# A change to a kernel

A Trainium2 kernel in raw Bass. Each change is traced through the code before it is run; then its result is given, and at the end why.

## The inputs

From the reference program:

~~~python
D_MODEL = 1024
BATCH = 1
SEQ = 256
DEPTH = 2
DEC_BATCH = 1
DEC_SEQ = 1024
PAST_LEN = 256
GRID_W = 64
EPS = 1e-6
ADA_CHUNKS = 6
DN_HEADS = 4
DN_DK = 128
DN_DV = 128
DN_CONV = 3
DN_CHUNK = 64
QK_WIDTH = DN_HEADS * DN_DK
V_WIDTH = DN_HEADS * DN_DV
POOL_WINDOWS = (2, 4, 8, 16)
POOL_GROUPS = 4
POOL_WIDTH = D_MODEL // 2
POOL_GW = POOL_WIDTH // POOL_GROUPS
OFF_Z = 2 * QK_WIDTH + V_WIDTH
OFF_AB = OFF_Z + V_WIDTH
OFF_POOL = OFF_AB + 4 * DN_HEADS
MIX0_IN = OFF_POOL + POOL_WIDTH
HY_WIDTH = D_MODEL
HY_ORDER = 2
HY_SHORT = 3
HY_EMB = 33
HY_BANDS = (HY_EMB - 1) // 2
HY_FFN = 64
HY_MAX_DECAY = math.log(1e-2) / 0.3
HY_MIN_DECAY = math.log(1e-2) / 1.5
FFN_HIDDEN = 2816
FFN_CONV = 3
kernel_name = 'hybrid_deltanet_pool_hyena_diffusion_step'
~~~

The reference program's inputs, by name, type and shape:

~~~text
x_prompt: float32 [1, 256, 1024]
x_sample: float32 [1, 1024, 1024]
state_l0_fwd: float32 [1, 4, 128, 128]
state_l0_bwd: float32 [1, 4, 128, 128]
c: float32 [1, 1024]
c_ctx: float32 [1024]
l0_ada_w: float32 [1024, 6144]
l0_ada_b: float32 [6144]
l0_norm1: float32 [1024]
l0_w_in: float32 [1024, 2576]
l0_dn_conv_w: float32 [3, 1536]
l0_dn_a_log: float32 [2, 4]
l0_dn_dt_bias: float32 [2, 4]
l0_dn_norm_w: float32 [128]
l0_pool_w: float32 [4, 128, 128]
l0_pool_scale: float32 [512]
l0_w_out: float32 [1024, 1024]
l0_norm2: float32 [1024]
l0_ffn_up: float32 [1024, 5632]
l0_ffn_conv_w: float32 [3, 3, 2816]
l0_ffn_conv_b: float32 [2816]
l0_ffn_down: float32 [2816, 1024]
l1_ada_w: float32 [1024, 6144]
l1_ada_b: float32 [6144]
l1_norm1: float32 [1024]
l1_w_in: float32 [1024, 3072]
l1_hy_short_w: float32 [3, 3072]
l1_hy_short_b: float32 [3072]
l1_hy_w1: float32 [33, 64]
l1_hy_b1: float32 [64]
l1_hy_w2: float32 [64, 64]
l1_hy_b2: float32 [64]
l1_hy_w3: float32 [64, 64]
l1_hy_b3: float32 [64]
l1_hy_w4: float32 [64, 4096]
l1_hy_freq: float32 [64]
l1_hy_bias: float32 [2, 1024]
l1_w_out: float32 [1024, 1024]
l1_norm2: float32 [1024]
l1_ffn_up: float32 [1024, 5632]
l1_ffn_conv_w: float32 [3, 3, 2816]
l1_ffn_conv_b: float32 [2816]
l1_ffn_down: float32 [2816, 1024]
final_norm: float32 [1024]
~~~

## The kernel

This version passes the check below. Parts that the changes do not touch are left out, as marked.

~~~python
import math
from contextlib import ExitStack
import concourse.bass as bass
import numpy as np
from concourse import mybir
F32 = mybir.dt.float32
F32R = mybir.dt.float32r
ALU = mybir.AluOpType
ACT = mybir.ActivationFunctionType
AX = mybir.AxisListType
P = 128
D = 1024
KD = D // P
NS, NP_ = 1024, 256
N = NS + NP_
# ... lines 16 to 46 left out
def constants():
    i = np.arange(P)
    r, c = i[:, None], i[None, :]
    sq = np.zeros((P, 8, P))
# ... lines 51 to 55 left out
    sq[:, 5] = np.where(c >= r, 0, -BIG)
    sq[:, 6] = np.where(c > r, 0, BIG)
    sq[:, 7] = np.where(c <= r, 0, -BIG)
# ... lines 59 to 63 left out
    inv = np.zeros((4, N))
    for g, w in enumerate(WINDOWS):
        for a, n, _ in GROUPS:
            t = np.arange(n)
            inv[g, a:a + n] = 1.0 / (np.clip(t + w - w // 2, 0, n) - np.clip(t - w // 2, 0, n))
    out = {"k_squares": sq.reshape(P, -1), "k_level": level.reshape(P, -1), "k_inv": inv}
# ... lines 70 to 116 left out
class Steps:
    def __init__(self, sem, names, rounds=1, before=0):
        self.sem, self.names, self.rounds, self.before = sem, list(names), rounds, before
        self.index = {s: i for i, s in enumerate(self.names)}
        assert len(self.index) == len(self.names)
        self.made = 0
    def at(self, step, round_=0):
        return self.before + round_ * len(self.names) + self.index[step] + 1
    def end(self):
        return self.before + self.rounds * len(self.names)
    def did(self, step, round_=0):
        self.made += 1
        assert self.before + self.made == self.at(step, round_), (self.names, step, round_, self.made)
        return self.sem, 1
def build(nc, A, OUT):
    with ExitStack() as ctx:
# ... lines 133 to 137 left out
        class Region:
            def __init__(self, a, b):
                self.a, self.b = a, b
            def take(self, *shape, dtype=F32):
                n = math.prod(shape)
                self.a = -(-self.a // 8) * 8
                assert self.a + n <= self.b, (self.a, n, self.b)
                pieces.append(nc.alloc_sbuf_tensor_at(f"piece{len(pieces)}", [P, n], dtype, offset=BASE + 4 * self.a))
                v = pieces[-1][:, :]
                self.a += n
                if len(shape) == 2:
                    v = v.rearrange("p (a b) -> p a b", b=shape[1])
                if len(shape) == 3:
                    v = v.rearrange("p (a b c) -> p a b c", b=shape[1], c=shape[2])
                return v
            def half(self, *shape):
                v = self.take(*shape, dtype=F32R)
                return v, v.bitcast(F32)
        XT_AT, HT_AT = 0, KD * N
        FIX_AT = HT_AT + 2 * KD * NH
        W_AT = FIX_AT + 1400
        XT = Region(XT_AT, HT_AT).take(KD, N)
        hr = Region(HT_AT, FIX_AT)
        (HHW, HHW32), (HLW, HLW32) = hr.half(KD, NH), hr.half(KD, NH)
        HH, HH32, HL = HHW[:, :, 0:N], HHW32[:, :, 0:N], HLW[:, :, 0:N]
        fix = Region(FIX_AT, W_AT)
# ... lines 164 to 180 left out
        def steps(name, names, rounds=1):
            handle, before = used.get(name) or (sem(name), 0)
            s = Steps(handle, names, rounds, before)
            used[name] = handle, s.end()
            return s
        landings = {}
        class Landing:
            def __init__(self, name, count):
                self.sem, self.before = landings.get(name) or (sem(name), 0)
                landings[name] = self.sem, self.before + 16 * count
            def at(self, k):
                return self.sem, self.before + 16 * k
        def ended(eng, *which):
            for s in which:
# ... lines 195 to 197 left out
            def add(f):
                progs[engine].append(f)
                return f
            return add
        w = Region(W_AT, ARENA)
# ... lines 203 to 209 left out
        CW = Region(ARENA - 256, ARENA).take(KD, P // 4)
# ... lines 211 to 259 left out
        def load_x(r, slots, pairs):
# ... lines 261 to 265 left out
            ac = steps("ac_x", ["square", "hi"], NT)
            def bank(t):
                return pairs[t % len(pairs)]
            def fetch(eng, t):
                if t >= slots:
                    eng.wait_ge(pe.sem, pe.at("hi", t - slots))
                    eng.wait_ge(ac.sem, ac.at("square", t - slots))
# ... lines 273 to 283 left out
            def low_channels(eng, t):
                eng.wait_ge(pe.sem, pe.at("lo", t))
                eng.tensor_copy(XT[:, 0:4, t * P:(t + 1) * P], PS[:, bank(t), :].rearrange("p (k t) -> p k t", t=P)).then_inc(*ve.did("lo", t))
                eng.wait_ge(ac.sem, ac.at("square", t))
                eng.tensor_reduce(SS[:, t:t + 1], SQX[t % 2], AX.X, ALU.add).then_inc(*ve.did("sum", t))
            def high_channels(eng, t):
# ... lines 290 to 292 left out
                eng.activation(SQX[t % 2], XR[t % slots], ACT.Square).then_inc(*ac.did("square", t))
                eng.wait_ge(pe.sem, pe.at("hi", t))
                eng.activation(XT[:, 4:8, t * P:(t + 1) * P], PS[:, bank(t) + 1, :].rearrange("p (k t) -> p k t", t=P), ACT.Copy).then_inc(*ac.did("hi", t))
            return [pe, ve, ac], fetch, turn, low_channels, high_channels
        w, h = Region(W_AT + 1024, W_AT + 8 * N), Region(HT_AT, HT_AT + KD * N)
# ... lines 298 to 300 left out
        w = Region(HT_AT + KD * N, FIX_AT)
        SS = Region(FIX_AT - N - 16, FIX_AT - N).take(NT)
# ... lines 303 to 308 left out
        veM = steps("ve_mod", ["mod", "plus", "scale", "last"])
# ... lines 310 to 346 left out
        def _(ve):
# ... lines 348 to 358 left out
            ve.tensor_tensor(MOD[:, 0, 0:16], PS[:, 4, 0:32].rearrange("p (m j) -> p m j", j=2), bcast(vec("l0_ada_b", 0, 16), 2), ALU.add)\
                .then_inc(*veM.did("mod"))
            ve.wait_ge(veM.sem, veM.at("mod"))
            ve.tensor_scalar(SCALE_A[:, 0], MOD[:, 0, 8:16, :], 1.0, None, ALU.add).then_inc(*veM.did("plus"))
            ve.wait_ge(veM.sem, veM.at("plus"))
            ve.tensor_tensor(SCALE_A[:, 0], SCALE_A[:, 0], bcast(vec("l0_norm1", 0, 8), 2), ALU.mult).then_inc(*veM.did("scale"))
            ve.tensor_copy(SCALE_A[:, 4], bcast(vec("final_norm", 0, 8), 2)).then_inc(*veM.did("last"))
# ... lines 366 to 383 stand in the diff
                names += [f"lo_s{k - 1}", f"lo_p{k - 1}"] if k - 1 in LO_ON_VE else []
            ve2 = steps("ve_norm", names)
            po_tiles = [k for k in range(KD) if k not in LO_ON_VE]
            po = steps("po_norm", [f"lo{k}" for k in po_tiles])
            def wait_lo(eng, k):
                eng.wait_ge(*((ve2.sem, ve2.at(f"lo_p{k}")) if k in LO_ON_VE else (po.sem, po.at(f"lo{k}"))))
# ... lines 390 to 396 stand in the diff
                eng.wait_ge(ve.sem, ve.at("diag"))
# ... lines 398 to 412 stand in the diff
                early["ac"](eng)
                for k in range(KD):
                    eng.wait_ge(ve2.sem, ve2.at(f"p{k}"))
                    for (a, n, j), g in zip(GROUPS, "sp"):
                        dst = (HH[:, k] if k in LO_ON_VE else T[k % 4])[:, a:a + n]
                        eng.activation(dst, T[k % 4][:, a:a + n], ACT.Identity, bias=shift(k, j)).then_inc(*ac3.did(f"{g}{k}"))
                    if k not in LO_ON_VE:
                        eng.wait_ge(ac3.sem, ac3.at(f"p{k}"))
# ... lines 421 to 426 stand in the diff
                eng.tensor_tensor(DIAG, over(ident, NT), bcast(SS, P), ALU.mult).then_inc(*ve.did("diag"))
                eng.wait_ge(pe.sem, pe.at("spread"))
                for k in range(KD + 1):
                    if k < KD:
                        if k >= 4:
                            wait_lo(eng, k - 4)
                        for (a, n, j), g in zip(GROUPS, "sp"):
                            eng.scalar_tensor_tensor(T[k % 4][:, a:a + n], XT[:, k, a:a + n], SCALE_A[:, which, k, j:j + 1], RS[:, a:a + n],
                                                     ALU.mult, ALU.mult).then_inc(*ve2.did(f"{g}{k}"))
                    if k - 1 in LO_ON_VE:
                        eng.wait_ge(ac3.sem, ac3.at(f"p{k - 1}"))
                        for (a, n, j), g in zip(GROUPS, "sp"):
                            eng.scalar_tensor_tensor(HL[:, k - 1, a:a + n], T[(k - 1) % 4][:, a:a + n], shift(k - 1, j), HH32[:, k - 1, a:a + n],
# ... lines 440 to 450 stand in the diff
                    eng.tensor_tensor(HL[:, k, :], T[k % 4], HH32[:, k, :], ALU.subtract).then_inc(*po.did(f"lo{k}"))
            return [pe, poS, ac, ac2, ac3, ve, ve2, po], wait_lo
        def first_norm(prev, shift, early):
            T = [Region(W_AT + i * N, W_AT + (i + 1) * N).take(N) for i in range(4)]
            DIAG = Region(FIX_AT - N, FIX_AT).take(NT, P)
# ... lines 456 to 459 left out
            ve = steps("ve_norm_first", ["inv", "diag"])
# ... lines 461 to 470 left out
            def _(eng):
                eng.wait_ge(ve.sem, ve.at("diag"))
# ... lines 473 to 476 left out
            def _(eng):
                ended(eng, *prev)
                eng.activation(SS, SS, ACT.Sqrt, scale=1.0 / D, bias=eps).then_inc(*ac2.did("root"))
                early["ac"](eng)
                for k in range(KD):
                    eng.wait_ge(ve2.sem, ve2.at(f"p{k}"))
                    for (a, n, j), g in zip(GROUPS, "sp"):
                        dst = (HH[:, k] if k in LO_ON_VE else T[k % 4])[:, a:a + n]
                        eng.activation(dst, T[k % 4][:, a:a + n], ACT.Identity, bias=shift(k, j)).then_inc(*ac3.did(f"{g}{k}"))
# ... lines 486 to 489 left out
            def _(eng):
                eng.wait_ge(ac2.sem, ac2.at("root"))
                ended(eng, *prev)
                eng.reciprocal(SS, SS).then_inc(*ve.did("inv"))
                eng.wait_ge(ve.sem, ve.at("inv"))
                eng.tensor_tensor(DIAG, over(ident, NT), bcast(SS, P), ALU.mult).then_inc(*ve.did("diag"))
                eng.wait_ge(pe.sem, pe.end())
                for k in range(KD + 1):
                    if k < KD:
                        if k >= 4:
                            wait_lo(eng, k - 4)
                        for (a, n, j), g in zip(GROUPS, "sp"):
                            eng.scalar_tensor_tensor(T[k % 4][:, a:a + n], XT[:, k, a:a + n], SCALE_A[:, 0, k, j:j + 1], RS[:, a:a + n],
                                                     ALU.mult, ALU.mult).then_inc(*ve2.did(f"{g}{k}"))
                    if k - 1 in LO_ON_VE:
                        eng.wait_ge(ac3.sem, ac3.at(f"p{k - 1}"))
                        for (a, n, j), g in zip(GROUPS, "sp"):
                            eng.scalar_tensor_tensor(HL[:, k - 1, a:a + n], T[(k - 1) % 4][:, a:a + n], shift(k - 1, j), HH32[:, k - 1, a:a + n],
                                                     ALU.add, ALU.subtract).then_inc(*ve2.did(f"lo_{g}{k - 1}"))
            @program("po")
            def _(eng):
                early["po"](eng)
# ... lines 512 to 517 left out
        class Rows:
            def __init__(self):
                self.pe = steps("pe_out_rows", [f"row{k}" for k in range(6)])
                self.after_tile = lambda eng, i: None
        spill = nc.dram_tensor("x_spill", (P, KD, N), F32, kind="Internal").ap()
        def weight_ring(region, count, raws=2, slots=None, name="w", first=None):
            RAW, HI, LO = slots or ([region.take(1024) for _ in range(raws)], [region.half(1024) for _ in range(2)], [region.half(1024) for _ in range(2)])
            class Ring:
# ... lines 526 to 536 left out
                def view(self, slot, shape):
                    return slot[:, 0:shape[0] * shape[1]].rearrange("p (a b) -> p a b", b=shape[1])
# ... lines 539 to 558 left out
        def product(eng, bank, weights, halves_of, first, last, chunks=CHUNKS):
# ... lines 560 to 565 left out
        def mod(layer, part):
            return lambda k, j: MOD[:, layer, 8 * part + k, j:j + 1]
        def mixer_even(before_norm, prev, h_ready, early):
            x_r = Region(XT_AT, HT_AT)
            PO, KT = x_r.take(HEADS, N), x_r.take(HEADS, N)
            r = Region(W_AT, ARENA - 256)
            QT, VT = r.take(HEADS, N), r.take(HEADS, N)
            late_at = r.a
            late = Region(r.a, r.a + 8712)
            ring_at = Region(r.a, r.a + 6144)
# ... lines 576 to 583 left out
            OT = Region(XT_AT, HT_AT).take(HEADS, N)
            top = Region(W_AT, W_AT + 2 * HEADS * N)
# ... lines 586 to 588 left out
            SQ = VT[:, 2, :]
            RBS = [VT[:, 1 if n in (1, 3, 5) else 3, :] for n in range(2 * HEADS)]
# ... lines 591 to 603 left out
            BW = [Region(W_AT + 5248 + 2048 * i, W_AT + 5248 + 2048 * (i + 1)).take(KD, 256) for i in range(2)]
            BR = [Region(W_AT + 9344 + 256 * i, W_AT + 9344 + 256 * (i + 1)).take(256) for i in range(2)]
# ... lines 606 to 635 left out
            def modulation(eng):
                eng.wait_ge(peBt.sem, peBt.end())
                for layer, lo, hi, at in ((0, 4 * NA, 48, 0), (1, 0, 4, (48 - 4 * NA) // 4)):
                    for odd in range(2):
# ... lines 640 to 643 left out
                        eng.tensor_tensor(out, two, bias, ALU.add).then_inc(*veB.did(f"mod{layer}{odd}"))
# ... lines 645 to 655 left out
            peN, veN = steps("pe_l2", ["s", "p"], N_L2), steps("ve_l2", ["inv", "mul"], N_L2)
            acN, acR = steps("ac_l2", ["sq"], N_L2), steps("ac_l2r", ["s", "p"], N_L2)
            s_spill = sem("x_spilled0")
            s_small, s_mask, s_inv = sem("mix0_small_landed"), sem("masks_landed"), sem("inv_landed")
            early.update(ac=lambda eng: [ring.hi(eng, i) for i in range(2)], po=lambda eng: [ring.lo(eng, i) for i in range(2)])
# ... lines 661 to 682 left out
            def _(eng):
                for i, (kind, g, at) in enumerate(tiles):
# ... lines 685 to 688 left out
                    if i == 1:
# ... lines 690 to 692 left out
                        eng.dma_start(spill, XT).then_inc(s_spill, 16)
                        fetch_half(eng, 2)
                        ended(eng, *prev)
# ... lines 696 to 731 left out
            def _(eng):
                for i in range(n_t):
# ... lines 734 to 738 left out
                    for k in range(KD):
                        if i == 0:
                            h_ready(eng, k)
                        if 0 <= n < N_L2 and k == KD // 2:
                            eng.wait_ge(acN.sem, acN.at("sq", n))
# ... lines 744 to 747 left out
                            for a in (0, 512):
                                m = eng.matmul(PSF[:, SUM + a:SUM + a + 512], ones, SQ[:, a:a + 512], start=True, stop=True)
                            m.then_inc(*peN.did("s", n))
                        if 0 <= n < N_L2 and k == KD - 1:
                            eng.wait_ge(acR.sem, acR.at("s", n))
                            eng.matmul(PSF[:, SUM:SUM + NP_], ones, SQ[:, NS:N], start=True, stop=True).then_inc(*peN.did("p", n))
# ... lines 754 to 784 left out
            def _(eng):
                for i, (kind, g, _) in enumerate(tiles):
# ... lines 787 to 793 left out
                    if 0 <= i - 7 < N_L2:
                        eng.wait_ge(peN.sem, peN.at("s", i - 7))
                        RB, before = RBS[i - 7], i - 8 if i == 14 else i - 9
                        if before >= 0:
                            eng.wait_ge(veN.sem, veN.at("mul", before))
# ... lines 799 to 834 left out
                    if 0 <= i - 6 < N_L2:
# ... lines 836 to 838 left out
                        eng.activation(SQ, t[:, gg, :], ACT.Square).then_inc(*acN.did("sq", i - 6))
# ... lines 840 to 846 left out
            def _(eng):
# ... lines 848 to 875 left out
                for i in range(12):
# ... lines 877 to 879 left out
                    if 0 <= i - 3 < N_L2:
                        RB, (t, gg, scale) = RBS[i - 3], norm_tiles[i - 3]
                        eng.wait_ge(acR.sem, acR.at("p", i - 3))
                        eng.reciprocal(RB, RB).then_inc(*veN.did("inv", i - 3))
                        eng.wait_ge(veN.sem, veN.at("inv", i - 3))
# ... lines 885 to 1209 left out
            def _(eng):
# ... lines 1211 to 1213 left out
                eng.dma_start(XT[:, HEADS:KD], spill[:, HEADS:KD]).then_inc(s_spill, 16)
                eng.wait_ge(poH.sem, poH.end())
                eng.dma_start(XT[:, 0:HEADS], spill[:, 0:HEADS]).then_inc(s_zb, 16)
# ... lines 1217 to 1219 left out
            def _(eng):
# ... lines 1221 to 1229 left out
                def squares(i):
                    eng.wait_ge(acH.sem, acH.at("sq", i))
# ... lines 1232 to 1234 left out
                def spread(q):
                    i, b = PIECES[q]
                    eng.wait_ge(veH.sem, veH.at(f"diag{i}"))
# ... lines 1238 to 1270 left out
            def _(eng):
                ended(eng, *part3)
                for i in range(HEADS):
                    if i >= 2:
                        eng.wait_ge(peH.sem, peH.at("t", i - 2))
                    eng.activation(SQ2[i % 2], OT[:, i, :], ACT.Square).then_inc(*acH.did("sq", i))
# ... lines 1277 to 1286 left out
            def _(eng):
                ended(eng, *part3)
                eng.wait_ge(s_zb, 32)
                for i in range(HEADS):
                    eng.wait_ge(acH.sem, acH.at("sq", i))
                    eng.scalar_tensor_tensor(OT[:, i, :], OT[:, i, :], vec("l0_dn_norm_w"), ZT[:, i, :], ALU.mult, ALU.mult).then_inc(*veH.did(f"gate{i}"))
                eng.wait_ge(acHr.sem, acHr.end())
                eng.reciprocal(SS, SS).then_inc(*veH.did("inv"))
                eng.wait_ge(veH.sem, veH.at("inv"))
                def diagonal(i):
                    if i >= 2:
                        eng.wait_ge(peHb.sem, peHb.at("b", 3 * (i - 2) + 2))
                    eng.tensor_tensor(DIAG[i % 2], over(ident, NT), bcast(SS[:, NT * i:NT * (i + 1)], P), ALU.mult).then_inc(*veH.did(f"diag{i}"))
# ... lines 1300 to 1313 left out
                for i, m in enumerate(OUT_ORDER):
# ... lines 1315 to 1317 left out
                    for a, n, j in GROUPS:
                        at = 1536 * (i % 2) + a
                        eng.scalar_tensor_tensor(XT[:, m, a:a + n], PSF[:, at:at + n], MOD[:, 0, 16 + m, j:j + 1],
                                                 XT[:, m, a:a + n], ALU.mult, ALU.add).then_inc(*veP.did("sp"[j], i))
# ... lines 1322 to 1332 left out
            def x_ready(eng, k):
                eng.wait_ge(veP.sem, veP.at("p", OUT_ORDER.index(k)))
            return x_ready, OUT_ORDER, part3 + part4, part4 + [ring_out.pe, ring_out.ac, ring_out.po, veP], out_rows, ring_out, veP
        def out_ring(first_at):
            even, odd = Region(W_AT + LATE + OUT_EVEN, ARENA), Region(W_AT + LATE + OUT_ODD, W_AT + LATE + OUT_EVEN)
            raws, his, los = [r.take(1024) for r in (even, odd)], [r.half(1024) for r in (even, odd)], [r.half(1024) for r in (even, odd)]
            return weight_ring(None, KD, 2, (raws, his, los), first=(first_at.take(1024), first_at.half(1024), first_at.half(1024)))
        def project(ring, weight, first_free, ring_free, w_free, prev, layer, x_back, row_wait, last_turns):
# ... lines 1341 to 1351 left out
            def _(eng):
                for i in range(KD):
# ... lines 1354 to 1357 left out
                    if i == 1:
                        ended(eng, *prev)
# ... lines 1360 to 1374 left out
            def _(eng):
                ended(eng, *prev)
# ... lines 1377 to 1379 left out
            def _(eng):
                ended(eng, *prev)
                eng.wait_ge(*x_back)
                for i in range(KD):
                    eng.wait_ge(ring.pe.sem, ring.pe.at("used", i))
                    for a, n, j in GROUPS:
                        at = 1536 * (i % 2) + a
                        eng.scalar_tensor_tensor(XT[:, i, a:a + n], PSF[:, at:at + n], MOD[:, layer, 16 + i, j:j + 1],
                                                 XT[:, i, a:a + n], ALU.mult, ALU.add).then_inc(*ve.did("sp"[j], i))
                    out_rows.after_tile(eng, i)
            def x_ready(eng, k):
                eng.wait_ge(ve.sem, ve.at("p", k))
            return x_ready, range(KD), w_free, [ring.pe, ring.ac, ring.po, ve], out_rows, ring, ve
# ... lines 1393 to 1395 left out
        def conv_glu(layer, x_in, order, w_free, prev, out_rows, ring_before, x_steps, tail=None):
            order = list(order)
            r = Region(W_AT, ARENA)
# ... lines 1399 to 1404 left out
            sq_r = Region(squares_at, r.a)
            SQ = [sq_r.take(N), sq_r.take(N)]
            DIAG = Region(squares_at + N, squares_at + 2 * N).take(NT, P)
# ... lines 1408 to 1417 left out
            SQ.append(Region(HT_AT + (KD - EARLY_U) * NH, HT_AT + (KD - EARLY_U + 1) * NH).take(N))
# ... lines 1419 to 1440 left out
            SQ_AT = (0, 1, 1, 1, 1, 2, 1, 2)
            U_ORDER = [("u", 0), ("q", 0), ("u", 1), ("q", 1), ("u", 2), ("q", 2), ("w", 0), ("u", 3), ("u", 4), ("q", 3), ("u", 5), ("u", 6), ("q", 4), ("q", 5), ("w", 1), ("u", 7), ("q", 6), ("q", 7)]
            acU = steps("ac_norm_u", sum([[f"s{q}", f"p{q}"] if kind == "u" else [f"sq{q}"] for kind, q in U_ORDER if kind != "w"], []))
            acU2 = steps("ac_norm_r", ["root"] + [f"rs{b}" for b in range(len(PIECES))])
            veU = steps("ve_norm_u", [f"c{q}" for q in range(KD)] + [f"d{q}" for q in range(KD)] + sum([[f"s{q}", f"p{q}"] for q in range(KD)], []))
            veU2 = steps("ve_norm_r", ["inv", "diag"])
            poU = steps("po_norm_sum", [f"add{q}" for q in range(1, KD)])
# ... lines 1448 to 1450 left out
            def remainder(eng, q):
                f = order[q]
                (_, uh), (ul, _) = U[q]
                eng.wait_ge(acU.sem, acU.at(f"p{q}"))
                for a, n, j in GROUPS:
                    eng.scalar_tensor_tensor(ul[:, a:a + n], XT[:, f, a:a + n], scale(f, j), uh[:, a:a + n], ALU.mult, ALU.subtract)\
                        .then_inc(*veU.did(f"{'sp'[j]}{q}"))
            def shifts(eng):
                ended(eng, *w_free)
                for q, f in enumerate(order):
                    eng.tensor_copy(U[q][0][0][:, N:N + 2], MOD[:, layer, shift_at + f, :]).then_inc(*veU.did(f"c{q}"))
                eng.wait_ge(veU.sem, veU.at(f"c{KD - 1}"))
                for q, f in enumerate(order):
# ... lines 1464 to 1472 left out
            def _(eng):
                ended(eng, *w_free)
                for kind, q in U_ORDER:
                    f = order[q]
# ... lines 1477 to 1480 left out
                    elif kind == "u":
# ... lines 1482 to 1485 left out
                        for a, n, j in GROUPS:
                            eng.activation(uh[:, a:a + n], XT[:, f, a:a + n], ACT.Copy, scale=scale(f, j)).then_inc(*acU.did(f"{'sp'[j]}{q}"))
                    else:
                        before = max((b for b in range(1, q) if SQ_AT[b] == SQ_AT[q]), default=0)
                        if before:
                            eng.wait_ge(poU.sem, poU.at(f"add{before}"))
                        elif SQ_AT[q] == 2:
                            eng.wait_ge(out_rows.pe.sem, out_rows.pe.at(f"row{KD - EARLY_U}"))
                        eng.activation(SQ[SQ_AT[q]], XT[:, f, :], ACT.Square).then_inc(*acU.did(f"sq{q}"))
                eng.wait_ge(peU.sem, peU.at("sum"))
                eng.activation(SSQ, PS[:, 7, 0:NT], ACT.Sqrt, scale=1.0 / D, bias=eps).then_inc(*acU2.did("root"))
                ended(eng, *prev)
# ... lines 1498 to 1501 left out
            def _(eng):
                for q in range(1, KD):
                    if q in (3, KD - 2):
                        ring.lo(eng, q // 4, size(q // 4))
                    eng.wait_ge(acU.sem, acU.at(f"sq{q}"))
                    if q > 1:
                        eng.wait_ge(poU.sem, poU.at(f"add{q - 1}"))
                    eng.tensor_tensor(SQ[0], SQ[0], SQ[SQ_AT[q]], ALU.add).then_inc(*poU.did(f"add{q}"))
            @program("ve")
            def _(eng):
                eng.wait_ge(acU2.sem, acU2.at("root"))
                eng.reciprocal(SSQ, SSQ).then_inc(*veU2.did("inv"))
                eng.wait_ge(veU2.sem, veU2.at("inv"))
                eng.tensor_tensor(DIAG, over(ident, NT), bcast(SSQ, P), ALU.mult).then_inc(*veU2.did("diag"))
            def statistics(eng):
                eng.wait_ge(poU.sem, poU.end())
                for t in range(NT):
                    m = eng.matmul(PS[:, 7, t:t + 1], SQ[0][:, t * P:(t + 1) * P], ones[:, 0:1], start=True, stop=True)
                m.then_inc(*peU.did("sum"))
            def spread(eng, b):
                a, n = PIECES[b]
                if b == 0:
                    eng.wait_ge(veU2.sem, veU2.at("diag"))
# ... lines 1525 to 1568 left out
            def _(eng):
                for i, (kind, j, mp) in enumerate(items):
# ... lines 1571 to 1580 left out
                    if kind in "ag":
                        for k, f in enumerate(order):
# ... lines 1583 to 1608 left out
                    before = [q for q in range(i) if items[q][0] in "ag"][-1]
                    rnd = 4 * j + mp
                    for half in range(2):
                        if items[i - 1][0] != "d":
                            eng.wait_ge(ve.sem, ve.at("scp" if half else "ev", items[before][1]))
# ... lines 1614 to 1623 left out
            def _(eng):
                eng.wait_ge(veZ.sem, veZ.end())
                for i, (kind, j, m) in enumerate(items):
# ... lines 1627 to 1641 left out
                        eng.wait_ge(ve.sem, ve.at("hid", j))
                        eng.activation(HIDS[j % SLOTS][0][0], CV, ACT.Copy).then_inc(*ac.did("hi", j))
                    else:
                        if tail and j == len(GROUPS_OF) - 1 and m:
                            if m == 1:
# ... lines 1647 to 1653 stand in the diff
                for i, (kind, j, m) in enumerate(items):
                    if tail and kind == "d" and j == len(GROUPS_OF) - 1 and m:
                        for k in (2 * m - 2, 2 * m - 1):
                            tail.add(eng, k)
# ... lines 1658 to 1663 left out
            def _(eng):
                ended(eng, *prev)
                eng.memset(PAD, 0.0).then_inc(*veZ.did("pad"))
                for i, (kind, j, mp) in enumerate(items):
                    if kind == "d" and j == len(GROUPS_OF) - 1 and mp == 0 and NQ:
                        eng.wait_ge(peQt.sem, peQt.end())
                        for odd in range(2):
# ... lines 1671 to 1673 left out
                            eng.tensor_tensor(out, two, bcast(bias, 2), ALU.add).then_inc(*veQ.did(f"mod{odd}"))
# ... lines 1675 to 1719 left out
                    else:
                        rnd = 4 * j + mp
                        for half in range(2):
                            eng.wait_ge(*((pe.sem, pe.at("used", i)) if half else (peD.sem, peD.at("half", rnd))))
                            mm = 2 * mp + half
                            for a, n, c in GROUPS:
                                at_ = 1536 * half + a
                                eng.scalar_tensor_tensor(XT[:, mm, a:a + n], PSF[:, at_:at_ + n], MOD[:, layer, 40 + mm, c:c + 1],
                                                         XT[:, mm, a:a + n], ALU.mult, ALU.add).then_inc(*veD.did("sp"[c] + str(half), rnd))
            def x_ready(eng, k):
                eng.wait_ge(veD.sem, veD.at(f"p{k % 2}", 4 * (len(GROUPS_OF) - 1) + k // 2))
            return x_ready, [peD, ring.pe, ring.ac, ring.po, ac, veZ, ve, veD, po, acU, acU2, veU, veU2, poU, peU] + ([peQ, peQt, acQ, veQ] if NQ else [])
# ... lines 1732 to 1734 left out
        JOBS = [(c, order) for c in range(NCH) for order in range(2)]
# ... lines 1736 to 1826 left out
        def mixer_hyena(before_norm, prev, h_ready, early):
            x_r, r = Region(XT_AT, HT_AT), Region(W_AT, ARENA)
            FW = r.take(25, P)
            mid = Region(r.a, r.b)
# ... lines 1831 to 1841 left out
            ring_at, r.a = Region(r.a, r.a + 5 * 1024), r.a + 5 * 1024
            PAD, CV = r.take(PADN), [r.take(PADN) for _ in range(2)]
            STG = r.take(NT, P)
            m_r = Region(XT_AT, HT_AT)
# ... lines 1846 to 1848 left out
            early.update(ac=lambda eng: [ring.hi(eng, i) for i in range(2)], po=lambda eng: [ring.lo(eng, i) for i in range(2)])
# ... lines 1850 to 1871 left out
                acF[g] = steps("ac_filter_" + g, [f"h{l}" for l in LEAVES[g]] + ["hx"], len(JOBS))
                acX[g] = steps("ac_window_" + g, [f"win{b}" for b in TAP_ORDER[g]], len(JOBS))
                half_t = T // 2
                tap_names = [[f"k{j}", f"k{j + half_t}"] + (["bias"] if j == 0 else []) + [f"r{j}", f"q{j}"] for j in range(half_t)]
                veF[g] = steps("ve_filter_" + g, sum(tap_names, []) + ([f"ft{i}" for i in range(N_TREE)] if g == "s" else []), len(JOBS))
# ... lines 1877 to 1883 stand in the diff
            for n in range(n_t + 1):
                if n in MLP_AT:
                    small += [(veM_, "arg", 5 * MLP_AT[n] + i) for i in range(5)]
                if n in LEAF_AT:
                    small += [(acF[g], "hx" if l == len(LEAVES[g]) else f"h{l}", LEAF_AT[n]) for g, l in ALL_LEAVES]
# ... lines 1889 to 1908 left out
            def _(eng):
                ended(eng, *before_norm)
                eng.dma_start(spill, XT).then_inc(s_x, 16)
                for n in range(2):
                    ring.load(eng, n, w_in[:, :, tile_of(n)[3] * P:(tile_of(n)[3] + 1) * P], (KD, P))
                ended(eng, *prev)
# ... lines 1915 to 1957 left out
            def _(eng):
# ... lines 1959 to 1969 left out
                def tap(f, g, b):
                    c, order = JOBS[f]
# ... lines 1972 to 1975 left out
                    for u in range(2):
                        at = 2 * b + u
                        m = eng.matmul(PS[:, bank, u * HC:(u + 1) * HC], HD[0:FFN64, base + at * P:base + (at + 1) * P],
                                       W4[0:FFN64, 2 * (at // T_OF[g]) + order, :], start=True, stop=True)
# ... lines 1980 to 2002 left out
                for n in range(n_t + 1):
# ... lines 2004 to 2007 left out
                    if n in MLP_AT:
                        for c in range(5):
                            behind[3 + c].append((mlp, MLP_AT[n], c))
# ... lines 2011 to 2024 left out
                    for k in range(KD):
                        if n < n_t:
                            if n == 0:
                                h_ready(eng, k)
# ... lines 2029 to 2038 left out
            def _(eng):
                ended(eng, *prev)
# ... lines 2041 to 2061 left out
                for n in range(n_t + 1):
# ... lines 2063 to 2078 left out
                    if n in MLP_AT:
                        f = MLP_AT[n]
# ... lines 2081 to 2092 left out
                    if n in MLP_AT:
                        i = 5 * MLP_AT[n] + 4
# ... lines 2095 to 2097 left out
            def _(eng):
                ended(eng, *prev)
# ... lines 2100 to 2102 left out
            def _(eng):
                ended(eng, *prev)
# ... lines 2105 to 2125 left out
                def taps(g, f):
                    ve, K, T, tn = veF[g], KB[g], TB[g], T_OF[g]
                    order = JOBS[f][1]
                    for j in range(tn // 2):
# ... lines 2130 to 2134 left out
                        if j == 0:
                            eng.tensor_tensor(K[0:1, 0, :], K[0:1, 0, :], BIAS[0:1, order, :], ALU.add).then_inc(*ve.did("bias", f))
# ... lines 2137 to 2141 left out
                for n in range(n_t + 1):
                    if n in MLP_AT:
                        for i in range(5 * MLP_AT[n], 5 * MLP_AT[n] + 4):
# ... lines 2145 to 2163 left out
                    if n in MLP_AT:
                        reduce(5 * MLP_AT[n] + 4)
# ... lines 2166 to 2172 left out
            x_r = Region(XT_AT, HT_AT)
            set_a = [x_r.take(16, HC), x_r.take(16, HC), x_r.take(4, HC), x_r.take(4, HC)]
            k_r, t_r = Region(HT_AT + KD // 2 * NH, HT_AT + KD * NH), Region(HT_AT + KD * NH + KD // 2 * NH, FIX_AT)
# ... lines 2176 to 2180 left out
            z_0 = Region(hd_at, hd_at + NT * HC).take(NT, HC)
# ... lines 2182 to 2185 left out
            QUEUE = [(c + i, order) for c in range(0, NCH, 2) for order in range(2) for i in range(2)]
            assert len(QUEUE) == nj
            XB = [X] * (nj - 1) + [Z[0]]
            turns = [k for k, (c, order) in enumerate(QUEUE) if order]
# ... lines 2190 to 2198 left out
            ORDER = {"s": (2, 3, 4, 5, 6, 7, 0, 1), "p": (0, 1)}
# ... lines 2200 to 2221 left out
            def wait_conv_bank(eng, g, k, kind, l):
# ... lines 2223 to 2227 left out
                elif k:
                    before = [l_ for l_ in ORDER[g] if bank_of(g, "i", l_) == bank_of(g, kind, l)][-1]
                    eng.wait_ge(acC[g].sem, acC[g].at(f"i{before}", k - 1))
# ... lines 2231 to 2278 left out
            def start_tree(eng, k):
                c, order = QUEUE[k]
# ... lines 2281 to 2295 left out
            w_ring = out_ring(Region(W_AT + 3200, W_AT + 7552))
# ... lines 2297 to 2304 left out
            def _(eng):
# ... lines 2306 to 2310 left out
                for k, (c, order) in enumerate(QUEUE):
# ... lines 2312 to 2315 left out
                    if order and c + 2 < NCH:
# ... lines 2317 to 2319 left out
                    if k + 1 == nj - 1:
# ... lines 2321 to 2325 left out
                        eng.dma_start(XT, spill).then_inc(s_x, 16)
                    elif k + 1 < nj:
                        if order:
# ... lines 2329 to 2334 left out
            def _(eng):
# ... lines 2336 to 2348 left out
                for k, (c, order) in enumerate(QUEUE):
# ... lines 2350 to 2352 left out
                    else:
                        eng.wait_ge(s_z[k % 2], 16 * (c // 2 + 1))
                        if order:
# ... lines 2356 to 2394 left out
            def _(eng):
# ... lines 2396 to 2402 left out
                for k, (c, order) in enumerate(QUEUE):
# ... lines 2404 to 2427 left out
            def _(eng):
# ... lines 2429 to 2450 left out
                def gate(g, k, last, scale):
                    order = QUEUE[k][1]
                    dst = XB[k] if order else Z[k % 2]
# ... lines 2454 to 2475 left out
            done = [peO, acO, veO, veT0, veT, acZ] + [x[g] for x in (peZ, peI, acC, veC, smC, veU) for g in "sp"]
            ring_free = [veT0, veT] + [x[g] for x in (peZ, peI, veC) for g in "sp"]
            def row_wait(eng, k):
                eng.wait_ge(veO.sem, veO.at(f"lo{k % 2}", k // 2))
# ... lines 2480 to 2495 stand in the diff
            def add(self, eng, k):
                if k:
                    eng.wait_ge(self.ac.sem, self.ac.at("sq", k))
                    if k > 1:
                        eng.wait_ge(self.po.sem, self.po.at(f"add{k - 1}"))
                    eng.tensor_tensor(self.SQ[0], self.SQ[0], self.SQ[k], ALU.add).then_inc(*self.po.did(f"add{k}"))
        final_rows = FinalRows()
        x_ready, prev = conv_glu(1, *mixer_hyena(before, prev, h_ready, early), tail=final_rows)
        def store(prev, x_ready):
            r = Region(W_AT, ARENA)
            OR = [r.take(D) for _ in range(NT)]
            RS = r.take(NT)
            SQ, acn, poS = final_rows.SQ, final_rows.ac, final_rows.po
# ... lines 2509 to 2516 left out
            ven = steps("ve_final_norm", ["add"] + [f"inv{b}" for b in range(len(PARTS))])
            s_o = sem("stored")
            def sums(eng, b):
                for tt in range(*PARTS[b]):
                    m = eng.matmul(PS[:, SUMS + b, tt:tt + 1], SQ[0][:, tt * P:(tt + 1) * P], ones[:, 0:1], start=True, stop=True)
                m.then_inc(*pen.did(f"sum{b}"))
            def turn(eng, t, half):
                for k in range(4):
                    m = eng.transpose(PS[:, pairs[t % EARLY] + half, k * P:(k + 1) * P], XT[:, 4 * half + k, t * P:(t + 1) * P], ident)
                m.then_inc(*pe.did(("lo", "hi")[half], t))
            @program("pe")
            def _(eng):
                ended(eng, *prev)
                eng.wait_ge(acn.sem, acn.at("gain", 3))
                turn(eng, 0, 0)
                eng.wait_ge(ven.sem, ven.at("add"))
# ... lines 2533 to 2544 left out
            def _(eng):
                eng.wait_ge(acn.sem, acn.at("sq", KD - 1))
                eng.wait_ge(poS.sem, poS.end())
                eng.tensor_tensor(SQ[0], SQ[0], SQ[KD - 1], ALU.add).then_inc(*ven.did("add"))
                for t in range(NT):
                    for b, (first, _) in enumerate(PARTS):
                        if t == (0, 1)[b]:
                            eng.wait_ge(acr.sem, acr.at(f"root{b}"))
                            part = RS[:, slice(*PARTS[b])]
                            eng.reciprocal(part, part).then_inc(*ven.did(f"inv{b}"))
                        if t == first:
                            eng.wait_ge(ven.sem, ven.at(f"inv{b}"))
                    eng.wait_ge(pe.sem, pe.at("lo", t))
                    eng.tensor_scalar(OR[t][:, 0:512], PS[:, pairs[t % EARLY], :], RS[:, t:t + 1], None, ALU.mult).then_inc(*ve.did("lo", t))
            @program("ac")
# ... lines 2560 to 2566 stand in the diff
                            eng.wait_ge(pen.sem, pen.at(f"sum{b}"))
                            eng.activation(RS[:, slice(*PARTS[b])], PS[:, SUMS + b, slice(*PARTS[b])], ACT.Sqrt, scale=1.0 / D, bias=eps).then_inc(*acr.did(f"root{b}"))
                        if t == first:
                            eng.wait_ge(ven.sem, ven.at(f"inv{b}"))
                    eng.wait_ge(pe.sem, pe.at("hi", t))
# ... lines 2572 to 2574 left out
            def _(eng):
                final_rows.add(eng, KD - 2)
# ... lines 2577 to 2584 left out
        store(prev, x_ready)
# ... lines 2586 to 2621 left out
~~~

## The check

Each version is built for the chip and then run in the instruction-level simulator with its race detector on. The run must end, and the outputs must be finite and agree with the reference within bounds. A version can fail by a data race, a semaphore race, a deadlock, NaN or inf, wrong values, a read of memory that it has not written, or a refusal by the build. The simulator fills memory that was never written with NaN and refuses most reads of bytes that still belong to an earlier tile.

## Change 1, to the kernel above

~~~diff
--- before.py
+++ after.py
@@ -366,18 +366,33 @@
         prev = [pe0, ve0, ve00, ac0, peA, peT0, veR, veM] + x_steps
         LO_ON_VE = (2, 5, 7)
         W_FREE = (W_AT, W_AT + 3 * N)
-        def norm(prev, x_ready, squares, which, shift, early, order=range(KD)):
-            r = Region(*squares)
-            SQ = [r.take(N) for _ in range(3)]
+        class BegunSquares:
+            def __init__(self):
+                r = Region(*W_FREE)
+                self.SQ = [r.take(N) for _ in range(3)]
+                self.ac = steps("ac_norm", ["sq"], KD)
+                self.po = steps("po_norm_sum", [f"add{k}" for k in range(1, KD - 1)])
+            def slot(self, k):
+                return self.SQ[1 + k % 2 if k else 0]
+            def square(self, eng, k):
+                if k >= 3:
+                    eng.wait_ge(self.po.sem, self.po.at(f"add{k - 2}"))
+                eng.activation(self.slot(k), XT[:, k, :], ACT.Square).then_inc(*self.ac.did("sq", k))
+            def add(self, eng, k):
+                if k:
+                    eng.wait_ge(self.ac.sem, self.ac.at("sq", k))
+                    if k > 1:
+                        eng.wait_ge(self.po.sem, self.po.at(f"add{k - 1}"))
+                    eng.tensor_tensor(self.SQ[0], self.SQ[0], self.slot(k), ALU.add).then_inc(*self.po.did(f"add{k}"))
+        def norm(prev, x_ready, begun, which, shift, early):
+            SQ, ac, poS, slot = begun.SQ, begun.ac, begun.po, begun.slot
             r = Region(W_AT + 3 * N, W_AT + 8 * N)
             T = [r.take(N) for _ in range(4)]
             DIAG, SS, RS = r.take(NT, P), SQ[1][:, 0:NT], psum(3, N)
-            ac = steps("ac_norm", ["sq"], KD)
             ac2 = steps("ac_norm_r", ["root"])
             ac3 = steps("ac_norm_m", sum([[f"s{k}", f"p{k}"] + ([] if k in LO_ON_VE else [f"hi{k}"]) for k in range(KD)], []))
             pe = steps("pe_norm", ["sum", "spread"])
-            poS = steps("po_norm_sum", [f"add{k}" for k in range(1, KD)])
-            ve = steps("ve_norm_r", ["inv", "diag"])
+            ve = steps("ve_norm_r", ["add", "inv", "diag"])
             names = []
             for k in range(KD + 1):
                 names += [f"s{k}", f"p{k}"] if k < KD else []
@@ -390,7 +405,7 @@
             @program("pe")
             def _(eng):
                 ended(eng, *prev)
-                eng.wait_ge(poS.sem, poS.end())
+                eng.wait_ge(ve.sem, ve.at("add"))
                 for t in range(NT):
                     m = eng.matmul(PS[:, 6, t:t + 1], SQ[0][:, t * P:(t + 1) * P], ones[:, 0:1], start=True, stop=True)
                 m.then_inc(*pe.did("sum"))
@@ -398,15 +413,11 @@
                 for b, (a, n) in enumerate(CHUNKS):
                     m = eng.matmul(PS[:, 3 + b, 0:n], ones, DIAG[:, a // P:(a + n) // P, :].rearrange("p t c -> p (t c)"), start=True, stop=True)
                 m.then_inc(*pe.did("spread"))
-            def slot(k):
-                return SQ[1 + k % 2 if k else 0]
             @program("ac")
             def _(eng):
-                for k, f in enumerate(order):
-                    x_ready(eng, f)
-                    if k >= 3:
-                        eng.wait_ge(poS.sem, poS.at(f"add{k - 2}"))
-                    eng.activation(slot(k), XT[:, f, :], ACT.Square).then_inc(*ac.did("sq", k))
+                for k in (KD - 2, KD - 1):
+                    x_ready(eng, k)
+                    begun.square(eng, k)
                 ended(eng, *prev)
                 eng.wait_ge(pe.sem, pe.at("sum"))
                 eng.activation(SS, PS[:, 6, 0:NT], ACT.Sqrt, scale=1.0 / D, bias=eps).then_inc(*ac2.did("root"))
@@ -421,6 +432,9 @@
                         eng.activation(HH[:, k, :], T[k % 4], ACT.Copy).then_inc(*ac3.did(f"hi{k}"))
             @program("ve")
             def _(eng):
+                eng.wait_ge(ac.sem, ac.at("sq", KD - 1))
+                eng.wait_ge(poS.sem, poS.end())
+                eng.tensor_tensor(SQ[0], SQ[0], slot(KD - 1), ALU.add).then_inc(*ve.did("add"))
                 eng.wait_ge(ac2.sem, ac2.at("root"))
                 eng.reciprocal(SS, SS).then_inc(*ve.did("inv"))
                 eng.wait_ge(ve.sem, ve.at("inv"))
@@ -440,11 +454,7 @@
                                                      ALU.add, ALU.subtract).then_inc(*ve2.did(f"lo_{g}{k - 1}"))
             @program("po")
             def _(eng):
-                for k in range(1, KD):
-                    eng.wait_ge(ac.sem, ac.at("sq", k))
-                    if k > 1:
-                        eng.wait_ge(poS.sem, poS.at(f"add{k - 1}"))
-                    eng.tensor_tensor(SQ[0], SQ[0], slot(k), ALU.add).then_inc(*poS.did(f"add{k}"))
+                begun.add(eng, KD - 2)
                 early["po"](eng)
                 for k in po_tiles:
                     eng.wait_ge(ac3.sem, ac3.at(f"hi{k}"))
@@ -1647,7 +1657,7 @@
                                 eng.wait_ge(pe.sem, pe.at("used", at[("g", KH - 1, 0)]))
                             for k in (2 * m - 2, 2 * m - 1):
                                 x_ready(eng, k)
-                                tail.square_and_gain(eng, k)
+                                tail.square(eng, k)
                         ring.hi(eng, i + 2, size(i + 2))
             @program("po")
             def _(eng):
@@ -1877,7 +1887,7 @@
             leaves_made = {"s": f"ft{N_TREE - 1}", "p": "q0"}
             LEAVES_FROM = 5
             BEFORE_TURN = 8
-            MLP_AT = {0: 0, 2: 1, 4: 2}
+            MLP_AT = {1: 0, 3: 1, 5: 2}
             TAP_AT = {6 + 2 * f: f for f in range(len(JOBS))}
             LEAF_AT = {8 + 2 * f: f for f in range(len(JOBS))}
             small = []
@@ -2480,16 +2490,18 @@
             return project(w_ring, A["l1_w_out"], [veC["s"]], ring_free, done, done, 1, (s_x, 32), row_wait, last_turns)
         before, early = prev, {}
         prev, h_ready = first_norm(prev, mod(0, 0), early)
-        x_ready, prev = conv_glu(0, *mixer_even(before, prev, h_ready, early))
+        mixed = mixer_even(before, prev, h_ready, early)
+        begun = BegunSquares()
+        x_ready, prev = conv_glu(0, *mixed, tail=begun)
         before, early = prev, {}
-        prev, h_ready = norm(prev, x_ready, W_FREE, 2, mod(1, 0), early)
+        prev, h_ready = norm(prev, x_ready, begun, 2, mod(1, 0), early)
         class FinalRows:
             def __init__(self):
                 h, hl = Region(HT_AT, HT_AT + 5 * NH), Region(HT_AT + KD * NH, HT_AT + (KD + 5) * NH)
                 self.SQ = [h.take(N) for _ in range(5)] + [hl.take(N) for _ in range(KD - 5)]
                 self.ac = steps("ac_final_norm", ["sq", "gain"], KD)
                 self.po = steps("po_final_norm", [f"add{k}" for k in range(1, KD - 1)])
-            def square_and_gain(self, eng, k):
+            def square(self, eng, k):
                 eng.activation(self.SQ[k], XT[:, k, :], ACT.Square).then_inc(*self.ac.did("sq", k))
                 eng.wait_ge(self.ac.sem, self.ac.at("sq", k))
                 eng.activation(XT[:, k, :], XT[:, k, :], ACT.Identity, bias=0.0, scale=vec("final_norm", k)).then_inc(*self.ac.did("gain", k))
@@ -2560,7 +2572,7 @@
             def _(eng):
                 for k in (KD - 2, KD - 1):
                     x_ready(eng, k)
-                    final_rows.square_and_gain(eng, k)
+                    final_rows.square(eng, k)
                 for t in range(NT):
                     for b, (first, _) in enumerate(PARTS):
                         if t == (0, 1)[b]:
~~~

### Trace

1. Hunks in diff order.
 - `norm`: the squares and running sum move to a class `BegunSquares`. Buffers are SQ at W_FREE = W_AT..W_AT+3N. Semaphores are `"ac_norm"` (one name, 8 rounds) and `"po_norm_sum"` (add1..add6).
 - `norm`: `poS` and `ac` now come from `begun`; `ve_norm_r` gains "add" and has three names.
 - pe: the wait before the column sums on PS bank 6 moves from `poS.end()` to `ve.at("add")`.
 - ac: only k = 6 and 7 are squared in `norm`; `order` is dropped.
 - ve: one added `tensor_tensor` adds slot(7) into SQ[0].
 - po: the add loop becomes `begun.add(eng, KD - 2)`.
 - conv_glu: `tail.square_and_gain` becomes `tail.square`.
 - hyena mixer: `MLP_AT` moves from tiles 0, 2, 4 to 1, 3, 5.
 - Driver: `begun = BegunSquares()` is made after `mixer_even(...)` and before `conv_glu(0, ..., tail=begun)`; `FinalRows.square` is renamed, and its caller in `store` with it.

2. Step names and Python checks. `names` for begun.ac is ["sq"] with 8 rounds, so at("sq", k) = before + k + 1. The tail issues k = 0..5 (m = 1, 2, 3 gives pairs 0-1, 2-3, 4-5), then `norm` issues 6 and 7; `did` counts 1..8 in order. For po, `add` with k = 0 does nothing; k = 1..5 in the tail and 6 in `norm` make add1..add6, matching `range(1, KD - 1)`. The assertion in `did` compares only this object's `made`, so it holds. `mixed` has the seven values that conv_glu takes after `layer`. The build therefore meets no refusal in these lines.

3. Does the tail's square overwrite live data in W_FREE? For k = 0 the tail calls `x_ready(eng, 0)`, which waits for veD "p0" of the last group's round 0. The previous `norm` also wrote SQ[0] after that wait alone, apart from ac's own program order. What differs is that ac still has `ring.hi` conversions to issue. The layout of conv_glu at W_AT (lines 1399 to 1404) is left out, so the overlap cannot be settled from print. This stays an open risk and carries little weight.

4. Slots of SQ: slot(0) = SQ[0], slot(1) = SQ[2], slot(2) = SQ[1], slot(3) = SQ[2]. Before square 3, ac waits for add1, which read SQ[2]. Before square 7 it waits for add5, which read slot(5) = SQ[2]. Square 6 waits for add4, which read SQ[1]. Reuse is covered by `eng.wait_ge(self.po.sem, self.po.at(f"add{k - 2}"))`, provided those values mean what they say.

5. Added ve instruction: it waits for sq 7 and for `poS.end()`, that is add6, then reads and writes SQ[0]. Both operands are in SBUF at fp32, legal for VectorE. pe then waits for "add" before reading SQ[0]. SS = SQ[1][:, 0:NT] is written by ac only after pe "sum", hence after add6 read SQ[1]. This chain closes on `eng.wait_ge(ve.sem, ve.at("add"))`.

6. Semaphore names. `steps(name, ...)` takes `before` from `used[name]` at construction and stores `s.end()`. It assumes that step lists sharing a name run in the order in which they are constructed. Which lists share a name with begun?
 - `"ac_norm"`: the printed lines show `"ac_norm_u"`, `"ac_norm_r"` and `"ac_norm_m"`, all different.
 - `"po_norm_sum"`: conv_glu has `poU = steps("po_norm_sum", [f"add{q}" for q in range(1, KD)])`. This is the same name.

7. Construction order for that name. In the old code conv_glu(0) made poU first (7 steps), and `norm` made poS afterwards, so poS began after poU's end and execution agreed. Now `BegunSquares()` is constructed before conv_glu(0). Call the count on entry b. begun.po gets before = b and end = b + 6. conv_glu(0) then makes poU with before = b + 6, so poU.at("add1") = b + 7 and poU.at("add2") = b + 8.

8. Execution on po. The poU program in conv_glu adds q = 1..7; the tail loop, over the items, comes later in conv_glu and acts only for `kind == "d"`, j the last group and m nonzero.
 - q = 1: po waits for acU "sq1", performs the add and increments the semaphore from b to b + 1.
 - q = 2: po waits for acU "sq2" and then for `poU.at("add1")` = b + 7. The semaphore stands at b + 1.
 The six missing increments are begun's add1..add6. They come from `tail.add` and `begun.add`, both later in the same po stream, behind this wait.

9. Execution on ac. For ("q", 2), SQ_AT[2] = 1 and SQ_AT[1] = 1, so `before` = 1 and ac runs `eng.wait_ge(poU.sem, poU.at("add1"))`, again b + 7. It stops before issuing sq2, so po stops even earlier, at its wait for sq2. Can another engine raise this semaphore? Only po calls `poU.did` and `self.po.did` on it. The assertion in `did` passes because poU counts relative to its own `before`; nothing at build time compares the shared count with issue order.

10. Consequences. `statistics` on pe waits for `poU.end()` = b + 13 and never passes, so veU2 "inv", the gated product and the last x_ready never happen. The tail squares are never reached, and no premature release occurs first: sems only fall short, by 6. Increments come from one engine in order, so no ambiguous pair of increments precedes the stop.

11. Remaining places. `ve_norm_r` and `ac_norm_r` are shared by conv_glu and `norm`, but `norm` is still constructed after conv_glu(0), so order and count agree. FinalRows has its own `"po_final_norm"`, which is why the layer-1 tail was unaffected by this. The `MLP_AT` shift moves both the `small` list and the programs through one dictionary; some of the consuming lines are left out, and they execute after the stall.

12. Weighing. The possible overlap in step 3 is undecidable and would come later. The stall of steps 7 to 9 is certain on every schedule: ac waits for b + 7 while the semaphore can reach only b + 1. The forecast is a hang in conv_glu(0)'s norm sums.

Verdict before the run: it deadlocks (chance of passing: 3 in 100).

### Result

The version deadlocked.

~~~text
DeadlockException: Deadlock detected!
simulate(): machine quiescent with 19 timeline(s) still parked — deadlock:
  core 0 I-24154: parked on SemWait { wait: SyncWait { sync_type: semaphore, id: 181, ant_name: Some("ac_norm_u"), wait_mode: sem_ge_imm, wait_value: Some(11), wait_reg: None }, receive_overhead_ns: 7 }
  core 0 I-29600: parked on SemWait { wait: SyncWait { sync_type: semaphore, id: 179, ant_name: Some("po_norm_sum"), wait_mode: sem_ge_imm, wait_value: Some(7), wait_reg: None }, receive_overhead_ns: 8 }
[cut]
~~~

## Trying a fix

Steps 7 to 9 found this: the `po_norm_sum` wait for 7 is `poU.at("add1")` with b = 0, at most 1 being reachable. The `ac_norm_u` wait for 11 belongs to another engine's line. `po_final_norm` serves, as begun is constructed and executed before FinalRows.

~~~diff
--- before.py
+++ after.py
@@ -372,5 +372,5 @@
                 self.SQ = [r.take(N) for _ in range(3)]
                 self.ac = steps("ac_norm", ["sq"], KD)
-                self.po = steps("po_norm_sum", [f"add{k}" for k in range(1, KD - 1)])
+                self.po = steps("po_final_norm", [f"add{k}" for k in range(1, KD - 1)])
             def slot(self, k):
                 return self.SQ[1 + k % 2 if k else 0]
~~~

Both poU lists keep po_norm_sum in construction order. Begun takes counts 1 to 6 of po_final_norm and FinalRows 7 to 12, all raised by po in that order, so no extra semaphore is needed. What remains is what the stall hid: the layer-0 tail's place among left-out weight and modulation lines, the W_FREE overlap and the shifted MLP tiles. Layer 1 already runs such a tail, so these risks weigh moderately. Chance of passing: 82 in 100.

The patched version passed the check.

The run confirms that the stall came from the shared name; the patched version was not run on a chip. The patch cures the fault and keeps the whole change. Begun's adds still share a count, now with those of `FinalRows`, so `BegunSquares` must stay constructed and executed before `FinalRows`. No other printed list needs mending. The `MLP_AT` hunk passed only together with the rest.

## Why change 1 failed

The deciding rule comes from the code: `steps(name, ...)` hands out counts on a shared semaphore in construction order, so the lists of one name must be executed in that order. Before the change, `norm` built its po list after `conv_glu(0)`, which protected these lines. A chip would hang too (not run): the Trainium skill's page on debugging hangs lists unsatisfiable semaphore waits as a cause.

The trace in hindsight. The trace's forecast was right. Steps 7 to 9 decided it.

Step 10 is false in "sems only fall short, by 6". That fits only the wait for add1: `ac_norm_u` stands at 8 against the printed 11, short by 3, and `poU.end()` is 13 against 1, short by 12.

Step 3 rested on the left-out layout of `conv_glu`. The patched version keeps the same regions and passed, so the simulator found no race there. Step 11 rested partly on left-out `MLP_AT` consumers; the patched version keeps that shift and passes.

To carry over. When the construction or the use of a step list is moved and its name is shared in a registry that assigns counts in construction order, compare construction order with issue order for every list of that name, since a per-object assertion cannot see the difference.
